# A change to a kernel

A Trainium2 kernel in raw Bass. Each change is traced through the code before it is run; then its result is given, and at the end why.

## The inputs

From the reference program:

~~~python
D_MODEL = 1024
BATCH = 1
SEQ = 512
DEPTH = 1
MIX_WIDTH = D_MODEL
MOBA_WIDTH = MIX_WIDTH // 2
MOBA_HEAD_DIM = 64
MOBA_HEADS = MOBA_WIDTH // MOBA_HEAD_DIM
MOBA_BLOCK = 256
MOBA_TOPK = 3
QUERY_CHUNK = 128
GDN_WIDTH = MIX_WIDTH - MOBA_WIDTH
GDN_HEAD_DIM = 128
GDN_HEADS = GDN_WIDTH // GDN_HEAD_DIM
GDN_CONV = 4
GDN_CHUNK = 64
IN_SPLITS = (MOBA_WIDTH,) * 4 + (GDN_WIDTH,) * 4 + (GDN_HEADS, GDN_HEADS)
IN_WIDTH = sum(IN_SPLITS)
RMS_EPS = 1e-6
NEG_INF = -1e30
A_HEADS = 4
A_DK = 128
A_DV = 128
A_CHUNK = 64
A_QK_W = A_HEADS * A_DK
A_V_W = A_HEADS * A_DV
B_HEADS = 8
B_KV_GROUPS = 2
B_HPG = B_HEADS // B_KV_GROUPS
B_HEAD_DIM = 64
B_Q_W = B_HEADS * B_HEAD_DIM
B_KV_W = B_KV_GROUPS * B_HEAD_DIM
CMP_LEN = 32
CMP_STRIDE = 16
CMP_HIDDEN = 256
SEL_LEN = 64
SEL_TOPK = 16
WINDOW = 512
Q_BLOCK = 128
FORCE_SCORE = 1e4
NEG = -1e30
ROPE_THETA = 500000.0
ROT_DIM = B_HEAD_DIM // 4
D_FF = 4 * D_MODEL
EPS = 1e-6
N_IN = int(sum(IN_SIZES))
def setup_inputs(seed=0):
    out = dict(first_inputs(seed))
    for name, value in second_inputs(seed + 1).items():
        if name != "x":
            out[name + "_2"] = value
    return out
def setup_inputs(seed=0):
    import zlib
    import numpy as np
    out = dict(_drawn_inputs(seed))
    spreads = {}
    factors = {'norm1_g_2': 5.4,
     'lb_param_2': 2.814,
     'hgrn_norm_g_2': 8.0,
     'cmp_pe_k_2': 8.0,
     'cmp_pe_v_2': 38.128,
     'cmp_w1_k_2': 2.87,
     'cmp_w2_k_2': 2.875,
     'norm2_g_2': 14.184,
     'final_g_2': 7.791}
    for name, (base, spread) in spreads.items():
        noise = np.random.default_rng([zlib.crc32(name.encode()), seed]).standard_normal(out[name].shape)
        drawn = base * np.exp(spread * noise) if base else spread * noise
        out[name] = __import__('jax').numpy.asarray(drawn.astype(out[name].dtype))
    for name, factor in factors.items():
        out[name] = (out[name] * factor).astype(out[name].dtype)
    return out
~~~

## The kernel

This version passes the check below. Parts that the changes do not touch are left out, as marked.

~~~python
from contextlib import ExitStack
import numpy as np
import concourse.bass as bass
from concourse import mybir
F32 = mybir.dt.float32
F32R = mybir.dt.float32r
I32 = mybir.dt.int32
ALU = mybir.AluOpType
ACT = mybir.ActivationFunctionType
AX = mybir.AxisListType.X
P = 128
T = 512
NT = T // P
D = 1024
KD = D // P
NC = 512
EPS = 1e-6
BIG = 1e30
H1, DH = 8, 64
HG, DG = 4, 128
# ... lines 21 to 25 left out
UPS = 4
D1_SLABS = 3
Q1_SLABS = 4
O1_SLABS = 2
# ... lines 30 to 38 left out
U_O1 = U_Q1 + UPS * Q1_SLABS
# ... lines 40 to 47 left out
SLAB_DZ = SLAB_D1 + D1_SLABS
SLAB_Q1 = SLAB_DZ + 1
SLAB_O1 = SLAB_Q1 + Q1_SLABS
SLAB_B2 = SLAB_O1 + O1_SLABS
# ... lines 52 to 107 left out
def slab_units(w):
    k, n = w.shape
    w = np.pad(w, ((0, 0), (0, NC - n))) if n < NC else w
    return w.reshape(k // (2 * P), 2, P, NC).transpose(0, 2, 1, 3).reshape(-1, P, 2 * NC)
def by_partition(v):
    return v.reshape(-1, P).T
def two_blocks(nc, units, consts, params, x, w_ba, norm_post, final_g, positions, pe_kv, w1_kv, w2_kv, out):
# ... lines 115 to 117 left out
    def sb(name, shape, dtype, at):
        return nc.alloc_sbuf_tensor_at(name, shape, dtype, offset=base + int(at * KB))
    with ctx:
# ... lines 121 to 124 left out
        SMALL = sb("small", [P, 384], F32, 14.5)
        raw = sb("w_raw", [P, RING, 2, NC], F32, 16)
        w_hi = sb("w_hi", [P, PARTS, 2, NC], F32R, 32)
        w_lo = sb("w_lo", [P, PARTS, 2, NC], F32R, 40)
        X = sb("residual", [P, NT, D], F32, 48)
        ht_hi = sb("ht_hi", [P, KD, T], F32R, 64)
        ht_lo = sb("ht_lo", [P, KD, T], F32R, 80)
        def const(name):
            a, b = CONST_COLS[name]
            return C[:, a:b]
# ... lines 135 to 137 left out
        ident = const("ident")
        PB = sb("feature_major", [P, 20, T], F32, 96)
        PA = sb("token_major", [P, 3, NT, NC], F32, 136)
        V1, Z1, DZ = PA[:, 0], PA[:, 1], PA[:, 2]
        xn = sb("normalized", [P, NT, D], F32, 160)
        wba = sb("w_ba_sb", [P, KD, 8], F32, 176)
        wba_hi = sb("w_ba_hi", [P, KD, P], F32R, 177)
        wba_lo = sb("w_ba_lo", [P, KD, P], F32R, 181)
        ba_row = sb("ba_row", [P, T], F32, 185)
        conv4 = sb("conv_sum", [P, 4, T], F32, 188)
        KM = sb("gdn_k_tok", [P, HG, NT, DG], F32, 160)
        VM = sb("gdn_v_tok", [P, HG, NT, DG], F32, 168)
        GO = sb("gdn_out", [P, NT, HG, DG], F32, 112)
        g_names = ("KT", "TG", "IB", "EG", "DEC", "AT", "INT", "QD", "KBG", "KDEC", "VB", "U", "TI", "S")
# ... lines 152 to 164 stand in the diff
        x_in = sem("x_in")
        wait_passed = sem("wait_passed")
        small_in = sem("small_in")
        raw_in = [sem(f"raw_in{j}") for j in range(RING)]
        hi_split = sem("hi_split")
# ... lines 170 to 172 left out
        acc_out = [sem(f"acc_out{b}") for b in range(4)]
# ... lines 174 to 178 left out
        class Steps:
# ... lines 180 to 186 left out
            def loop(self, count, per):
                start = self.at
                with self.eng.Fori(0, count) as i:
                    self.at = i * per + start
                    before = self.made
                    yield i
                    assert self.made - before == per, (self.made - before, per)
                self.at = start + count * per
# ... lines 195 to 201 left out
        def weight_piece(pe, unit, j, b, k0, hi, lo, slab, first, last, tokens_out):
# ... lines 203 to 205 left out
            if first:
                pe.wait_ge(acc_out[b], slab)
            for kk in range(2):
                k = k0 + kk
                cols = slice(b * P, (b + 1) * P)
                if tokens_out:
                    w = (w_hi[:, slot, kk], w_lo[:, slot, kk])
                    a = (hi[:, k, cols], lo[:, k, cols])
                    done = split_product(pe, acc[b][:], a, w, first and kk == 0, last and kk == 1)
                else:
                    w = (w_hi[:, slot, kk, cols], w_lo[:, slot, kk, cols])
                    a = (hi[:, k], lo[:, k])
                    done = split_product(pe, acc[b][:], w, a, first and kk == 0, last and kk == 1)
# ... lines 219 to 222 left out
        def weight_slab(pe, unit, hi, lo, slab, tokens_out, units=UPS, operand=None, in_turn=False):
# ... lines 224 to 226 left out
            for j, b in order:
                if operand is not None and b == 0:
                    pe.wait_ge(operand[0], operand[1] + (2 * j + 2))
                weight_piece(pe, unit + j, j, b, 2 * j, hi, lo, slab, j == 0, j == units - 1, tokens_out)
        def slab_in_pieces(pe, unit, hi, lo, slab, tokens_out):
            at = [0]
            def fill(n):
                for p in range(at[0], min(at[0] + n, 4 * UPS)):
                    j, b = divmod(p, 4)
                    weight_piece(pe, unit + j, j, b, 2 * j, hi, lo, slab, j == 0, j == UPS - 1, tokens_out)
                at[0] += n
            return fill
        def wait_bank(eng, b, slab, last_unit):
            if b < 3:
# ... lines 241 to 253 stand in the diff
            for k in range(chunks):
                act.wait_ge(flipped, count + k + 1)
                nc.scalar.activation(hi[:, k], aux[k % 4][:], ACT.Copy, scale=weight(k)).then_inc(flip_hi, 1)
        def flip_lo_part(eng, hi, lo, chunks, count, weight):
            for k in range(chunks):
                eng.wait_ge(flip_hi, count + k + 1)
# ... lines 260 to 262 left out
        FLIP1, FLIP_MIXED = 0, KD
        FLIP2 = FLIP_MIXED + KD
        FLIP_A, FLIP_B = FLIP2 + KD, FLIP2 + KD + 4
        FLIP3 = FLIP_B + 4
# ... lines 267 to 274 left out
                                                    op0=ALU.add, op1=ALU.mult))
        def small(a, n):
            return SMALL[:, a:a + n]
        ss, rstd, tmp4 = small(0, 4), small(4, 4), small(8, 4)
# ... lines 279 to 284 stand in the diff
        scored = sem("scored")
        biased = sem("biased")
        probs = sem("probs_ready")
        probs_flipped = sem("probs_flipped")
# ... lines 289 to 298 left out
        def attention_on_tensor(pe, first, B, keys, values, filler):
            with pe.Fori(0, 2) as i:
                fill = filler(i)
                def scores(n):
                    if n >= BODY:
                        return
                    pair, (h, t) = n // 8, divmod(n % 8, NT)
                    if n % 8 == 0:
                        pe.wait_ge(q_staged, i * 2 + (first // 8 + pair + 1))
# ... lines 308 to 310 left out
                    nc.tensor.matmul(B.scores[n % B.ring][:, :w], B.q_st[:, pair, t * P:(t + 1) * P],
                                     keys(i, pair, h)[:, :w], start=True, stop=True).then_inc(scored, 1)
# ... lines 313 to 321 left out
                def weigh(n):
                    pair, (h, t) = n // 8, divmod(n % 8, NT)
# ... lines 324 to 340 left out
        def attention_on_scalar(act, first, B, after_body):
            with act.Fori(0, 2) as i:
                def move(n):
                    w = (n % NT + 1) * P
                    act.wait_ge(probs_flipped, i * BODY + (first + n + 1))
                    nc.scalar.activation(B.pt[:, n % 2, :w], B.flips[n % len(B.flips)][:, :w],
                                         ACT.Copy).then_inc(probs_out, 1)
                for n in range(BODY + B.ring - 1):
                    if n < BODY:
                        w = (n % NT + 1) * P
                        act.wait_ge(biased, i * BODY + (first + n + 1))
                        nc.scalar.activation(B.pr[:, n % B.ring, :w], B.pr[:, n % B.ring, :w], ACT.Exp,
                                             scale=-1.0, bias=nmin[:, n:n + 1],
                                             accum_out=psum_[:, n:n + 1]).then_inc(probs, 1)
# ... lines 355 to 357 left out
        def attention_on_vector(eng, first, B, step, queries, bias, gate, result, after_pair, extra):
            for i in step.loop(2, (16 if gate is None else 32) + 2 * extra):
                for pair in range(2):
                    nc.vector.tensor_scalar(B.q_st[:, pair], queries(i, pair), -DH ** -0.5, None,
                                            ALU.mult).then_inc(q_staged, 1)
                def negate(n):
# ... lines 364 to 369 left out
                    nc.vector.tensor_tensor_reduce(
                        out=B.pr[:, n % B.ring, :w], in0=B.scores[n % B.ring][:, :w], in1=bias(h)[:, T - w:],
                        scale=1.0, scalar=3.0e38, op0=ALU.add, op1=ALU.min,
                        accum_out=nmin[:, n:n + 1]).then_inc(biased, 1)
                def finish(n):
                    pair, (h, t) = n // 8, divmod(n % 8, NT)
# ... lines 376 to 378 left out
                    if gate is not None:
                        op = ALU.add
                        step(nc.vector.tensor_tensor(rs8[:, n:n + 1], rs8[:, n:n + 1], gate(i, pair, h, t),
                                                     ALU.mult))
                    nc.vector.scalar_tensor_tensor(out=result(i, pair, h, t),
                                                   in0=B.values[n % len(B.values)][:, :DH],
                                                   scalar=rs8[:, n:n + 1], in1=result(i, pair, h, t),
                                                   op0=ALU.mult, op1=op).then_inc(values_used, 1)
                for n in range(BODY + B.ring):
# ... lines 388 to 394 stand in the diff
        names = ("x_squares normalized ba_split ba_product ba_row_out ba_flipped ba_tanh ba_in ba_exps "
                 "sp_log conv_done conv_silu k_padded g_flip g_copy g_square g_reduced gate_sums "
                 "gate_cols gate_exps gate_done tg_ready row_sums qk_ready e_ready dec_in dec_ready u0 "
                 "t0 t0_out masked merged x_ready x_out tx_ready solved wt_ready wn_out vn_ready vn_out "
                 "o_ready o_out o_square z_silu mixed_squares post_done go_done ").split()
        on = {n: sem(n) for n in names}
        def as_heads(bank):
            return bank[:].rearrange("p (h t) -> p h t", h=HG)
        def tile_of(buf, first, n):
            return buf[:, first:first + HG, bass.ts(n, P)]
        def heads(column):
            return column.rearrange("p (t h) -> p t h", h=HG)
        def spread(column, n):
            return column.unsqueeze(2).to_broadcast([P, HG, n])
        def each_head(table):
            return table.unsqueeze(1).to_broadcast([P, HG, table.shape[1]])
        moba_banks = Banks([aux[0], aux[1], acc[0], acc[1]], [aux[2], acc[2]], [aux[3], acc[3]], q_st1, pr1, pt1)
        PB2 = sb("feature_major_2", [P, 16, T], F32, 96)
        PA2 = sb("token_major_2", [P, 3, NT, NC], F32, 128)
        VH, AG, VSW = PA2[:, 0], PA2[:, 1], PA2[:, 2]
        YB = sb("y_b", [P, NT, NC], F32, 152)
        OA = sb("hgrn_out", [P, NT, HG, DG], F32, 152)
        hn = ("F", "LF", "KK", "B", "E", "EI", "ET", "QD", "KD", "KL", "QL", "KTM", "AM", "SS", "SQ")
# ... lines 418 to 432 left out
        vcz = sb("cmp_values", [P, 2, 4, DH], F32, 134)
# ... lines 434 to 451 left out
        mn8, sm8 = small(64, 8), small(72, 8)
        names2 = ("x2_squares normalized2 lb_in lb_tanh gate_th h_th h_f h_lf h_b h_exps h_tail h_et "
# ... lines 454 to 456 left out
                 "normalized3 square_s ffhi_s fflo_s x4_squares final_s trig_in rope_done g_silu ").split()
# ... lines 458 to 466 left out
        def hgrn_head_on_tensor(pe, h, fill):
# ... lines 468 to 472 left out
            for t in range(NT):
                a, m, z = t * P, t * P + CHUNKS, (t + 1) * P
                nc.tensor.matmul(aux[1][0:CHUNKS, a:m], HB["KD"][:, a:m], HB["QD"][:, a:m], start=True, stop=True)
                nc.tensor.matmul(aux[1][0:CHUNKS, m:z], HB["KT"][:, a:m], HB["QD"][:, m:z], start=True, stop=True)
                done = nc.tensor.matmul(aux[1][CHUNKS:P, m:z], HB["KD"][:, m:z], HB["QD"][:, m:z],
# ... lines 478 to 481 left out
            for t in range(NT - 1):
                done = nc.tensor.matmul(aux[2][:, t * P:(t + 1) * P], HB["KTM"][:, t * P:(t + 1) * P],
                                        VH[:, t, bass.ts(h, P)], start=True, stop=True)
# ... lines 485 to 487 left out
            for t in range(NT):
                o = aux[3][:, t * P:(t + 1) * P]
                done = nc.tensor.matmul(o, HB["AM"][:, t * P:(t + 1) * P], VH[:, t, bass.ts(h, P)],
                                        start=True, stop=t == 0)
                if t:
                    done = nc.tensor.matmul(o, HB["QL"][:, t * P:(t + 1) * P], HB["SS"][:, (t - 1) * P:t * P],
                                            start=False, stop=True)
# ... lines 495 to 502 stand in the diff
            for b in range(4):
                pe.wait_ge(acc_out[b], SLAB_Q2)
            for by_token in (False, True):
                with pe.Fori(2 * by_token, 2 * by_token + 2) as h:
                    fill = slab_in_pieces(pe, h * UPS + U_Q2, ht_hi, ht_lo, h + SLAB_Q2, by_token)
                    hgrn_head_on_tensor(pe, h, fill)
            pe.wait_ge(on["rope_done"], 1)
            for n, ch in enumerate(ROPED):
                if n >= 2:
                    pe.wait_ge(on["rot_used"], n - 1)
                nc.tensor.matmul(aux[n % 2][:], const("rope_swap"), PB2[:, ch], start=True,
# ... lines 514 to 534 left out
            for g in range(2):
                for hh in range(2):
                    done = nc.tensor.matmul(aux[1][:, g * DH:(g + 1) * DH], hid4[:, hh, g], w2[:, 1, hh, 0:DH],
# ... lines 538 to 557 left out
            for first, s in ((SELECTED, 0), (WINDOW, 1)):
                attention_on_tensor(
                    pe, first, branch_banks, lambda i, pair, h: kz2[:, s, h],
                    lambda i, pair, h, j: VSW[:, j, s * P + h * DH:s * P + (h + 1) * DH],
                    lambda i: slab_in_pieces(pe, i * UPS + (U_GATE + 2 * UPS * s), ht_hi, ht_lo,
                                             i + (SLAB_GATE + 2 * s), False))
# ... lines 564 to 571 stand in the diff
                                operand=(flip_lo, (FLIP_A, FLIP_B)[part]))
# ... lines 573 to 580 stand in the diff
                                operand=(flip_lo, FLIP3))
                with pe.Fori(0, 2) as n:
                    weight_slab(pe, f * U_HALF + n * FF2_UNITS + (U_FF + UPS * FF1_SLABS), ff_hi, ff_lo,
                                f * SLABS_HALF + n + (SLAB_FF + FF1_SLABS), True, units=FF2_UNITS,
                                operand=(on["fflo_s"], f * 16 + 1))
        def hgrn_head_on_scalar(act, h):
# ... lines 587 to 596 left out
            nc.scalar.activation(HB["KTM"][:], aux[0][:], ACT.Copy).then_inc(on["h_ktm"], 1)
            act.wait_ge(on["h_o"], h + 1)
            nc.scalar.activation(OA[:, :, h], aux[3][:].rearrange("p (t d) -> p t d", t=NT),
                                 ACT.Copy).then_inc(on["h_oa"], 1)
            nc.scalar.activation(HB["SQ"][:], aux[3][:], ACT.Square).then_inc(on["h_oa"], 1)
        def act_second(act):
            for t in range(NT):
                act.wait_ge(on["post_done"], t + 1)
                nc.scalar.activation(xn[:, t], X[:, t], ACT.Square,
                                     accum_out=ss[:, t:t + 1]).then_inc(on["x2_squares"], 1)
            act.dma_start(pos[:], positions).then_inc(pos_in, 16)
            flip_hi_part(act, ht_hi, KD, FLIP2, lambda k: param("norm1", k))
            with act.Fori(0, B2_SLABS) as i:
                for b in range(4):
                    wait_bank(act, b, i + SLAB_B2, i * UPS + (U_B2 + UPS - 1))
                    nc.scalar.activation(PB2[:, i * 4 + b], acc[b][:], ACT.Copy).then_inc(acc_out[b], 1)
            for b in range(4):
                wait_bank(act, b, SLAB_AI, U_AI + UPS - 1)
                nc.scalar.activation(VH[:, b], acc[b][:], ACT.Copy).then_inc(acc_out[b], 1)
# ... lines 616 to 619 left out
            for by_token in (False, True):
                with act.Fori(2 * by_token, 2 * by_token + 2) as h:
                    hgrn_head_on_scalar(act, h)
                    for b in range(4):
                        wait_bank(act, b, h + SLAB_Q2, h * UPS + (U_Q2 + UPS - 1))
                        target = PA2[:, h + -1, b] if by_token else PB2[:, h * 4 + (8 + b)]
                        nc.scalar.activation(target, acc[b][:], ACT.Copy).then_inc(acc_out[b], 1)
            for b in range(4):
                act.wait_ge(acc_out[b], SLAB_GATE)
            nc.scalar.activation(AG, AG, ACT.Silu).then_inc(on["g_silu"], 1)
            act.wait_ge(on["h_summed"], HG + 1)
# ... lines 631 to 637 left out
            for kv in range(2):
                for g in range(2):
                    src = PB2[g * DH:(g + 1) * DH, 12 + kv]
                    act.dma_start(kc2[0:DH, kv, g], src).then_inc(on["cmp_moved"], 16)
                    act.dma_start(kc2[DH:P, kv, g, 0:T - 1], src[:, 1:T]).then_inc(on["cmp_moved"], 16)
# ... lines 643 to 656 left out
            for t in range(NT):
# ... lines 658 to 660 left out
                nc.scalar.activation(pct[:].rearrange("p g q -> p (g q)"), aux[1][:, 0:2 * P],
                                     ACT.Copy).then_inc(on["c_flip_out"], 1)
                act.wait_ge(on["c_values"], t + 1)
                nc.scalar.activation(YB[:, t], aux[2][:], ACT.Copy).then_inc(on["c_out"], 1)
            for first, s, gate in ((SELECTED, 0, gate_a), (WINDOW, 1, gate_b)):
                def gates_out(i):
                    for b in range(4):
                        wait_bank(act, b, i + (SLAB_GATE + 2 * s), i * UPS + (U_GATE + 2 * UPS * s + UPS - 1))
                        alone(act)
                        nc.scalar.activation(gate[:, i * 4 + b], acc[b][:], ACT.Tanh,
                                             scale=0.5).then_inc(acc_out[b], 1)
# ... lines 672 to 679 left out
            for t in range(NT):
                act.wait_ge(acc_out[t], SLAB_FF)
                nc.scalar.activation(xn[:, t], X[:, t], ACT.Square,
                                     accum_out=ss[:, t:t + 1]).then_inc(on["x3_squares"], 1)
            flip_hi_part(act, ht_hi, KD, FLIP3, lambda k: param("norm2", k))
            with act.Fori(0, FF_HALVES) as f:
                with act.Fori(0, FF1_SLABS) as i:
                    for b in range(4):
                        act.wait_ge(on["fflo_s"], f * 16 + i * 4 + 1)
                        wait_bank(act, b, f * SLABS_HALF + i + SLAB_FF, f * U_HALF + i * UPS + (U_FF + UPS - 1))
                        nc.scalar.activation(ff_r[:, b], acc[b][:], ACT.Relu).then_inc(acc_out[b], 1)
                    for b in range(4):
                        act.wait_ge(on["square_s"], f * 16 + i * 4 + (b + 1))
                        nc.scalar.activation(ff_hi[:, i * 4 + b], ff_s[:, b], ACT.Copy).then_inc(on["ffhi_s"], 1)
            act.dma_start(fin_w[:], final_g).then_inc(fin_in, 16)
            for t in range(NT):
                act.wait_ge(acc_out[t], SLAB_FF + FF_HALVES * SLABS_HALF)
                nc.scalar.activation(xn[:, t], X[:, t], ACT.Square,
                                     accum_out=ss[:, t:t + 1]).then_inc(on["x4_squares"], 1)
        TWO_PI_PARTS = (6.28125, 2029.0 / 2 ** 20, 2 * np.pi - 6.28125 - 2029.0 / 2 ** 20)
        ROUND = 1.5 * 2 ** 23
        def dve_second(eng, step):
            V = nc.vector
            def normalize(squares, target):
# ... lines 704 to 706 left out
                for t in range(NT):
                    V.tensor_scalar(xn[:, t], X[:, t], rstd[:, t:t + 1], None, ALU.mult).then_inc(target, 1)
# ... lines 709 to 736 left out
            for b in range(4):
                eng.wait_ge(acc_out[b], SLAB_AI)
# ... lines 739 to 755 left out
                step(V.tensor_tensor(HB["KD"][:], HB["KK"][:], HB["EI"][:], ALU.mult))
# ... lines 757 to 789 left out
            eng.wait_ge(on["h_summed"], HG + 1)
# ... lines 791 to 834 left out
            for g in range(2):
                rows = slice(g * DH, (g + 1) * DH)
                step(V.tensor_copy(kcz[rows, g], aux[0][rows, g * CMP_C:(g + 1) * CMP_C]))
            for h in range(4):
                rows = slice(h * CMP_C, (h + 1) * CMP_C)
                done = V.tensor_copy(vcz[rows, :, h], aux[1][rows, 0:2 * DH].rearrange("p (g d) -> p g d", g=2))
# ... lines 841 to 844 left out
            for t in range(NT):
                hide = each_of_8(const("cmp_hide")[:, t * CMP_C:(t + 1) * CMP_C])
                keep = each_of_8(const("cmp_keep")[:, t * CMP_C:(t + 1) * CMP_C])
                eng.wait_ge(on["c_scores"], t + 1)
                step(V.scalar_tensor_tensor(out=lc[:], in0=aux[0][:, 0:256].rearrange("p (h c) -> p h c", h=8),
                                            scalar=-DH ** -0.5, in1=hide, op0=ALU.mult, op1=ALU.add))
# ... lines 851 to 862 left out
            for first, branch in ((SELECTED, 1), (WINDOW, 2)):
                eng.wait_ge(values_used, first + 1)
                attention_on_vector(
                    eng, first, branch_banks, step, lambda i, pair: PB2[:, i * 2 + (8 + pair)],
# ... lines 867 to 873 stand in the diff
                slab, unit = s * 2 + SLAB_BR, s * 4 + U_BR
                eng.wait_ge(on["mt_lo_s"], s * 4 + 1)
                for b in range(4):
                    wait_bank(eng, b, slab, unit + 1)
                    V.scalar_tensor_tensor(out=MM[:, b], in0=gate_a[:, s * 4 + b], scalar=1.0, in1=acc[b][:],
                                           op0=ALU.add, op1=ALU.mult).then_inc(acc_out[b], 1)
                for b in range(4):
                    wait_bank(eng, b, slab + 1, unit + 3)
                    V.scalar_tensor_tensor(out=TM[:, b % 2], in0=gate_b[:, s * 4 + b], scalar=1.0, in1=acc[b][:],
                                           op0=ALU.add, op1=ALU.mult).then_inc(acc_out[b], 1)
                    eng.wait_ge(acc_out[b], slab + 2)
# ... lines 885 to 889 left out
            def add_to_residual(slab, last_unit, n):
                for b in range(4):
                    wait_bank(eng, b, slab, last_unit)
                    cols = X[:, b, bass.ts(n, NC)]
                    V.tensor_tensor(cols, cols, acc[b][:], ALU.add).then_inc(acc_out[b], 1)
            with eng.Fori(0, O2_SLABS) as i:
                add_to_residual(i + SLAB_O2, i * UPS + (U_O2 + UPS - 1), i)
            normalize(on["x3_squares"], on["normalized3"])
            flip_lo_part(eng, ht_hi, ht_lo, KD, FLIP3, lambda k: param("norm2", k))
            with eng.Fori(0, FF_HALVES) as f:
                with eng.Fori(0, FF1_SLABS) as i:
                    for b in range(4):
                        eng.wait_ge(acc_out[b], f * SLABS_HALF + i + (SLAB_FF + 1))
# ... lines 903 to 907 left out
                with eng.Fori(0, 2) as n:
                    add_to_residual(f * SLABS_HALF + n + (SLAB_FF + FF1_SLABS),
                                    f * U_HALF + n * FF2_UNITS + (U_FF + UPS * FF1_SLABS + FF2_UNITS - 1), n)
            eng.wait_ge(on["x4_squares"], NT)
            eng.wait_ge(fin_in, 16)
            step(V.tensor_scalar(ss, ss, 1.0 / D, EPS, ALU.mult, ALU.add))
            rsqrt(step, ss, rstd, tmp4)
            for t in range(NT):
                V.scalar_tensor_tensor(out=xn[:, t], in0=X[:, t], scalar=rstd[:, t:t + 1], in1=fin_w[:],
                                       op0=ALU.mult, op1=ALU.mult).then_inc(on["final_s"], 1)
        def sp_rest(sp):
            rows = out.rearrange("(t p) d -> p t d", p=P)
            for t in range(NT):
                sp.wait_ge(on["final_s"], t + 1)
                sp.dma_start(rows[:, t], xn[:, t]).then_inc(stored, 16)
# ... lines 923 to 927 left out
        def _(sp):
            sp.dma_start(X[:], x.rearrange("(t p) d -> p t d", p=P)).then_inc(x_in, 16)
# ... lines 930 to 959 left out
        def delta_tile_on_tensor(pe, n, fill):
# ... lines 961 to 966 left out
            nc.tensor.matmul(aux[1][:], const("ones"), G["IB"][:], start=True, stop=True).then_inc(on["row_sums"], 1)
            per_head(aux[2], lambda h: G["KT"][:, h], lambda h: G["KT"][:, h])
            per_head(aux[3], lambda h: G["KT"][:, h],
                     lambda h: PB[:, h, bass.ts(n, P)]).then_inc(on["qk_ready"], 1)
            fill(4)
            pe.wait_ge(on["u0"], n + 1)
            for h in range(HG):
# ... lines 974 to 994 left out
            for h in range(HG):
# ... lines 996 to 1002 left out
            for h in range(HG):
# ... lines 1004 to 1006 left out
                                 start=False, stop=True)
            per_head(aux[3], lambda h: G["KDEC"][:, h], lambda h: G["VN"][:, h]).then_inc(on["o_ready"], 1)
        @block.tensor
        def _(pe):
# ... lines 1011 to 1018 stand in the diff
            for k in range(KD):
                done = split_product(pe, aux[2][:], (wba_hi[:, k], wba_lo[:, k]),
                                     (ht_hi[:, k], ht_lo[:, k]), k == 0, k == KD - 1)
            done.then_inc(on["ba_product"], 1)
# ... lines 1023 to 1029 left out
            for n in range(12):
# ... lines 1031 to 1034 left out
                for t in range(NT):
                    done = nc.tensor.transpose(aux[n % 2][:, t * P:(t + 1) * P],
                                               PB[:, n, t * P:(t + 1) * P], ident)
                done.then_inc(on["g_flip"], 1)
            pe.wait_ge(on["gate_sums"], 1)
            nc.tensor.matmul(aux[2][:, 0:16], const("tri"), gcol, start=True, stop=True)
            nc.tensor.matmul(aux[2][:, 16:32], const("ones"), gcol, start=True,
                             stop=True).then_inc(on["gate_cols"], 1)
            fill(2)
            for by_token in (False, True):
                with pe.Fori(2 * by_token, 2 * by_token + 2) as n:
                    fill = slab_in_pieces(pe, n * UPS + U_Q1, ht_hi, ht_lo, n + SLAB_Q1, by_token)
                    delta_tile_on_tensor(pe, n, fill)
            pe.wait_ge(on["k_padded"], 1)
            for b in range(4):
                pe.wait_ge(acc_out[b], SLAB_O1)
# ... lines 1051 to 1059 stand in the diff
            pe_second(pe)
        def delta_tile_on_scalar(act, n):
            act.wait_ge(on["row_sums"], n + 1)
            nc.scalar.activation(G["EG"][:], aux[0][:], ACT.Exp).then_inc(on["e_ready"], 1)
            act.wait_ge(on["dec_in"], n + 1)
            nc.scalar.activation(G["DEC"][:], G["DEC"][:], ACT.Exp).then_inc(on["dec_ready"], 1)
            act.wait_ge(on["t0"], n + 1)
            nc.scalar.activation(G["TI"][:], aux[0][:], ACT.Copy).then_inc(on["t0_out"], 1)
            for m in range(6):
                act.wait_ge(on["x_ready"], n * 6 + m + 1)
                nc.scalar.activation(G["XS"][:], aux[1][:], ACT.Copy).then_inc(on["x_out"], 1)
            act.wait_ge(on["wt_ready"], n + 1)
            nc.scalar.activation(G["WN"][:], aux[0][:], ACT.Copy, scale=-1.0).then_inc(on["wn_out"], 1)
            act.wait_ge(on["vn_ready"], n + 1)
            nc.scalar.activation(G["VN"][:], aux[1][:], ACT.Copy).then_inc(on["vn_out"], 1)
        @block.scalar
        def _(act):
            for count in (*acc_out, on["conv_silu"]):
                act.sem_inc(count, 1)
            act.wait_ge(x_in, 16)
            for t in range(NT):
                nc.scalar.activation(xn[:, t], X[:, t], ACT.Square,
                                     accum_out=ss[:, t:t + 1]).then_inc(on["x_squares"], 1)
            act.wait_ge(consts_in, 32)
            flip_hi_part(act, ht_hi, KD, FLIP1, lambda k: param("norm_pre", k))
            with act.Fori(0, D1_SLABS) as i:
                for b in range(4):
                    wait_bank(act, b, i + SLAB_D1, i * UPS + (U_D1 + UPS - 1))
                    nc.scalar.activation(PB[:, i * 4 + b], acc[b][:], ACT.Copy).then_inc(acc_out[b], 1)
                for b in range(4):
                    act.wait_ge(on["conv_done"], i * 4 + (b + 1))
                    alone(act)
                    nc.scalar.activation(PB[:, i * 4 + b], conv4[:, b], ACT.Silu).then_inc(on["conv_silu"], 1)
            act.wait_ge(on["ba_product"], 1)
            nc.scalar.activation(ba_row[0:8], aux[2][0:8, :], ACT.Copy).then_inc(on["ba_row_out"], 1)
# ... lines 1095 to 1097 left out
            nc.scalar.activation(nega, param("a_log", 0, HG), ACT.Exp).then_inc(on["ba_tanh"], 1)
# ... lines 1099 to 1101 left out
            for n in range(12):
# ... lines 1103 to 1105 left out
                if n < 4:
                    nc.scalar.activation(sq[:], aux[n % 2][:], ACT.Square).then_inc(on["g_copy"], 1)
                elif n < 8:
                    nc.scalar.activation(sq[:], aux[n % 2][:], ACT.Square).then_inc(on["g_square"], 1)
                    nc.scalar.activation(KM[:, n - 4], aux[n % 2][:], ACT.Copy).then_inc(on["g_copy"], 1)
                else:
                    nc.scalar.activation(VM[:, n - 8], aux[n % 2][:], ACT.Copy).then_inc(on["g_copy"], 1)
            for b in range(4):
                wait_bank(act, b, SLAB_DZ, U_DZ + UPS - 1)
                nc.scalar.activation(DZ[:, b], acc[b][:], ACT.Silu).then_inc(acc_out[b], 1)
# ... lines 1116 to 1120 left out
            for by_token in (False, True):
                with act.Fori(2 * by_token, 2 * by_token + 2) as n:
                    delta_tile_on_scalar(act, n)
                    for b in range(4):
                        wait_bank(act, b, n + SLAB_Q1, n * UPS + (U_Q1 + UPS - 1))
                        target = PA[:, n + -2, b] if by_token else PB[:, n * 4 + (12 + b)]
                        nc.scalar.activation(target, acc[b][:], ACT.Copy).then_inc(acc_out[b], 1)
                    act.wait_ge(on["o_out"], n + 1)
                    nc.scalar.activation(G["XS"][:], GO[:, n], ACT.Square).then_inc(on["o_square"], 1)
# ... lines 1130 to 1147 stand in the diff
            step = Steps(eng, dve)
            for count in (values_used, on["g_reduced"], on["h_summed"], on["mt_lo_s"], on["fflo_s"]):
                eng.sem_inc(count, 1)
            V = nc.vector
            def row_norm(squares, n, width):
                step(V.tensor_scalar(ss, ss, 1.0 / width, EPS, ALU.mult, ALU.add))
                rsqrt(step, ss, rstd, tmp4)
# ... lines 1155 to 1162 left out
            row_norm(ss, NT, D)
            for t in range(NT):
                V.tensor_scalar(xn[:, t], X[:, t], rstd[:, t:t + 1], None, ALU.mult).then_inc(on["normalized"], 1)
            eng.wait_ge(consts_in, 32)
            flip_lo_part(eng, ht_hi, ht_lo, KD, FLIP1, lambda k: param("norm_pre", k))
            for i in step.loop(3, 12):
                eng.wait_ge(on["conv_silu"], i * 4 + 1)
                for b in range(4):
                    eng.wait_ge(acc_out[b], i + (SLAB_D1 + 1))
                    src = PB[:, i * 4 + b]
                    taps = PAR[:, bass.ds(i * 16 + (PARAM_COLS["conv"][0] + 4 * b), 4)]
# ... lines 1174 to 1184 left out
            step(V.tensor_tensor(bv[:, :, 4:8], bv[:, :, 4:8],
                                 param("dt_bias", 0, HG).unsqueeze(1).to_broadcast([P, NT, HG]), ALU.add))
# ... lines 1187 to 1193 left out
            V.scalar_tensor_tensor(out=heads(gcol), in0=heads(gcol), scalar=-1.0,
                                   in1=nega.unsqueeze(1).to_broadcast([P, NT, HG]), op0=ALU.mult,
                                   op1=ALU.mult).then_inc(on["gate_sums"], 1)
            sums = ssq.rearrange("p (s t h) -> p s t h", s=2, h=HG)
# ... lines 1198 to 1205 left out
            step(V.tensor_scalar(c_rq, rq, DG ** -0.5, None, ALU.mult))
            eng.wait_ge(on["gate_exps"], 2)
            step(V.tensor_tensor(c_kbg, c_bk, eg, ALU.mult))
            step(V.tensor_copy(t32, aux[2][:, 0:32]))
            V.tensor_tensor(dl, t32[:, 16:32], t32[:, 0:16], ALU.subtract).then_inc(on["gate_done"], 1)
            eng.wait_ge(on["gate_exps"], 3)
            step(V.tensor_tensor(c_kdec, rk, dl, ALU.mult))
# ... lines 1213 to 1219 stand in the diff
                V.tensor_tensor(G["IB"][:], each_head(ident), spread(c_bk[:, four], P),
                                ALU.mult).then_inc(on["tg_ready"], 1)
                step(V.tensor_tensor(G["KBG"][:], KM[:, :, n], spread(c_kbg[:, four], DG), ALU.mult))
                step(V.tensor_tensor(G["KDEC"][:], KM[:, :, n], spread(c_kdec[:, four], DG), ALU.mult))
                step(V.tensor_tensor(G["VB"][:], VM[:, :, n], spread(beta[:, four], DG), ALU.mult))
                eng.wait_ge(on["qk_ready"], n + 1)
                eng.wait_ge(on["e_ready"], n + 1)
                row_decay = aux[0][:].rearrange("p (h t) -> p h t", h=HG)
                step(V.tensor_tensor(G["DEC"][:], row_decay, spread(gc_col[:, four], P), ALU.subtract))
                V.tensor_tensor(G["DEC"][:], G["DEC"][:], each_head(const("future")),
                                ALU.add).then_inc(on["dec_in"], 1)
                step(V.tensor_tensor(G["QD"][:], tile_of(PB, 0, n), G["EG"][:], ALU.mult))
                eng.wait_ge(on["dec_ready"], n + 1)
                step(V.tensor_tensor(G["DEC"][:], G["DEC"][:], spread(rk[:, four], P), ALU.mult))
# ... lines 1234 to 1236 left out
                step(V.tensor_tensor(G["MA0"][:], G["AT"][:], each_head(const("level1")), ALU.mult))
                V.tensor_tensor(G["U"][:], each_head(ident), G["MA0"][:], ALU.subtract).then_inc(on["u0"], 1)
                def mask_level(m):
                    V.tensor_tensor(G[f"MA{(m + 1) % 2}"][:], G["AT"][:], each_head(const(f"level{LEVELS[m + 1]}")),
# ... lines 1241 to 1245 left out
                for m in range(5):
                    eng.wait_ge(on["tx_ready"], n * 11 + 2 * m + 1)
                    V.tensor_tensor(G["TI"][:], G["TI"][:], as_heads(aux[2]), ALU.subtract).then_inc(on["merged"], 1)
                    eng.wait_ge(on["tx_ready"], n * 11 + 2 * m + 2)
# ... lines 1250 to 1255 stand in the diff
                step(V.tensor_tensor(G["S"][:], G["S"][:], spread(egl[:, four], DG), ALU.mult))
                step(V.tensor_tensor(G["S"][:], G["S"][:], as_heads(aux[3]), ALU.add))
                V.tensor_tensor(GO[:, n], as_heads(aux[2]), spread(c_rq[:, four], DG),
# ... lines 1259 to 1295 stand in the diff
    from concourse.bass_utils import run_bass_kernel_spmd
    a = {k: np.asarray(v) for k, v in inputs.items()}
    w, w2 = a["w_in"][0], a["w_in_2"][0]
    q2 = w2[:, 2048:2560].reshape(D, 2, 4, DH).transpose(0, 2, 1, 3).reshape(D, NC)
    kv = w2[:, 2560:3328]
    gate = w2[:, 3352:5400]
    at = lambda m, *starts: [m[:, c:c + NC] for c in starts]
    slabs = at(w, 2048, 2560, 3072, 3584, 0, 512, 1024, 1536)
    slabs += at(a["w_out"][0], 0, NC)
# ... lines 1305 to 1307 left out
    slabs += at(gate, 0, NC, D, D + NC)
    for s in range(2):
        slabs += at(a["w_br_a_2"][0], s * NC) + at(a["w_br_b_2"][0], s * NC)
    slabs += [a["w_out_2"][0][:, n:n + NC] for n in (0, NC)]
    for f in range(FF_HALVES):
        half = slice(f * FF // 2, (f + 1) * FF // 2)
        slabs += [a["w_ff1_2"][0][:, half][:, i * NC:(i + 1) * NC] for i in range(FF1_SLABS)]
        slabs += [a["w_ff2_2"][0][half, n:n + NC] for n in (0, NC)]
# ... lines 1316 to 1330 left out
    w2c = np.stack([a["cmp_w2_k_2"][0], a["cmp_w2_v_2"][0]]).reshape(2, 2, P, DH).transpose(2, 0, 1, 3)
    arrays = {
# ... lines 1333 to 1336 left out
        "w_ba": w[:, 4096:4104].reshape(KD, P, 8).transpose(1, 0, 2).reshape(P, 8 * KD),
# ... lines 1338 to 1352 left out
~~~

## The check

Each version is built for the chip and then run in the instruction-level simulator with its race detector on. The run must end, and the outputs must be finite and agree with the reference within bounds. A version can fail by a data race, a semaphore race, a deadlock, NaN or inf, wrong values, a read of memory that it has not written, or a refusal by the build. The simulator fills memory that was never written with NaN and refuses most reads of bytes that still belong to an earlier tile.

## Change 1, to the kernel above

~~~diff
--- before.py
+++ after.py
@@ -152,13 +152,13 @@
         G = {n: sb(f"gdn_{n}", [P, HG, DG], F32, 176 + 2 * i) for i, n in enumerate(g_names)}
         sq = sb("gdn_squares", [P, NT, DG], F32, 204)
         G["MA0"], G["MA1"], G["XS"], G["WN"], G["VN"] = G["TG"], G["IB"], G["EG"], G["DEC"], G["TG"]
-        kz = sb("k_padded", [P, 4, 2, T], F32, 160)
+        kz = sb("k_padded", [P, 4, 2, T], F32, 96)
         q_st1 = sb("q_staged", [P, 2, T], F32, 176)
         pr1 = sb("probs", [P, 4, T], F32, 180)
         pt1 = sb("probs_t", [P, 2, T], F32, 188)
         alibi = sb("alibi_bias", [P, 2, T], F32, 192)
         mixed = sb("mixed", [P, NT, D], F32, 96)
-        post_w = sb("norm_post_sb", [P, D], F32, 112)
+        post_w = sb("norm_post_sb", [P, D], F32, 196)
         acc = [nc.alloc_psum_tensor(f"acc{b}", [P, NC], F32) for b in range(4)]
         aux = [nc.alloc_psum_tensor(f"aux{b}", [P, NC], F32) for b in range(4)]
         consts_in = sem("consts_in")
@@ -241,13 +241,15 @@
                 eng.wait_ge(acc_ready[b], slab + 1)
             else:
                 eng.wait_ge(unit_used, last_unit + 1)
-        def flip_on_tensor(pe, source, chunks, count):
+        def flip_on_tensor(pe, source, chunks, count, tiles_ready):
             for k in range(chunks):
                 n = count + k
                 if n >= 4:
                     pe.wait_ge(flip_lo, n - 3)
                     pe.wait_ge(flip_hi, n - 3)
                 for t in range(NT):
+                    if k == 0 and tiles_ready is not None:
+                        pe.wait_ge(tiles_ready, t + 1)
                     done = nc.tensor.transpose(aux[k % 4][:, t * P:(t + 1) * P], source(t, k), ident)
                 done.then_inc(flipped, 1)
         def flip_hi_part(act, hi, chunks, count, weight):
@@ -279,6 +281,7 @@
         beta, gcol, ba, rkq, ssq = small(16, 16), small(32, 16), small(48, 32), small(80, 32), small(112, 32)
         eg, egl, dl, c_bk = small(144, 16), small(160, 16), small(176, 16), small(192, 16)
         c_kbg, c_kdec, c_rq, rk_c = small(208, 16), small(224, 16), small(240, 16), small(256, 16)
+        half_ss = small(340, 8)
         go_ss, go_rs, t32, nega = small(272, 16), small(288, 16), small(304, 32), small(336, 4)
         nmin, psum_, rs8 = small(0, 16), small(48, 16), small(80, 16)
         q_staged = sem("q_staged")
@@ -388,7 +391,7 @@
                     if n < BODY:
                         negate(n)
                         if n % 8 == 7:
-                            after_pair()
+                            after_pair(i, n // 8)
                     if n >= B.ring:
                         finish(n - B.ring)
         post_in = sem("post_in")
@@ -495,8 +498,7 @@
             done.then_inc(on["h_o"], 1)
             fill(3)
         def pe_second(pe):
-            pe.wait_ge(on["normalized2"], NT)
-            flip_on_tensor(pe, lambda t, k: xn[:, t, k * P:(k + 1) * P], KD, FLIP2)
+            flip_on_tensor(pe, lambda t, k: xn[:, t, k * P:(k + 1) * P], KD, FLIP2, on["normalized2"])
             with pe.Fori(0, B2_SLABS) as i:
                 weight_slab(pe, i * UPS + U_B2, ht_hi, ht_lo, i + SLAB_B2, False, operand=(flip_lo, FLIP2))
             weight_slab(pe, U_AI, ht_hi, ht_lo, SLAB_AI, True)
@@ -564,8 +566,8 @@
             pe.wait_ge(values_used, WINDOW + STEPS + 1)
             for b in range(4):
                 pe.wait_ge(acc_out[b], SLAB_BR)
-            flip_on_tensor(pe, lambda t, k: AG[:, t, k * P:(k + 1) * P], 4, FLIP_A)
-            flip_on_tensor(pe, lambda t, k: YB[:, t, k * P:(k + 1) * P], 4, FLIP_B)
+            flip_on_tensor(pe, lambda t, k: AG[:, t, k * P:(k + 1) * P], 4, FLIP_A, None)
+            flip_on_tensor(pe, lambda t, k: YB[:, t, k * P:(k + 1) * P], 4, FLIP_B, None)
             with pe.Fori(0, 2) as s:
                 for part, (hi, lo) in enumerate(((ya_hi, ya_lo), (yb_hi, yb_lo))):
                     weight_slab(pe, s * 4 + (U_BR + 2 * part), hi, lo, s * 2 + (SLAB_BR + part), False, units=2,
@@ -573,8 +575,7 @@
             for i in range(O2_SLABS):
                 weight_slab(pe, i * UPS + U_O2, mt_hi, mt_lo, i + SLAB_O2, True, operand=(on["mt_lo_s"], 1),
                             in_turn=i == O2_SLABS - 1)
-            pe.wait_ge(on["normalized3"], NT)
-            flip_on_tensor(pe, lambda t, k: xn[:, t, k * P:(k + 1) * P], KD, FLIP3)
+            flip_on_tensor(pe, lambda t, k: xn[:, t, k * P:(k + 1) * P], KD, FLIP3, on["normalized3"])
             with pe.Fori(0, FF_HALVES) as f:
                 with pe.Fori(0, FF1_SLABS) as i:
                     weight_slab(pe, f * U_HALF + i * UPS + U_FF, ht_hi, ht_lo, f * SLABS_HALF + i + SLAB_FF, False,
@@ -867,7 +868,7 @@
                     lambda h: const("causal"),
                     lambda i, pair, h, t: sg[:, t, bass.ds(i * 6 + (3 * pair + 12 * h + branch), 1)],
                     lambda i, pair, h, t: YB[:, t, bass.ds(i * 2 * DH + (pair * DH + 4 * DH * h), DH)],
-                    lambda: None, 0)
+                    lambda i, pair: None, 0)
             flip_lo_part(eng, ya_hi, ya_lo, 4, FLIP_A, lambda k: param("hgrn_norm"))
             flip_lo_part(eng, yb_hi, yb_lo, 4, FLIP_B, lambda k: 1.0)
             with eng.Fori(0, 2) as s:
@@ -1011,8 +1012,7 @@
             for count in (*acc_ready, scored):
                 pe.sem_inc(count, 1)
             pe.wait_ge(consts_in, 32)
-            pe.wait_ge(on["normalized"], NT)
-            flip_on_tensor(pe, lambda t, k: xn[:, t, k * P:(k + 1) * P], KD, FLIP1)
+            flip_on_tensor(pe, lambda t, k: xn[:, t, k * P:(k + 1) * P], KD, FLIP1, on["normalized"])
             with pe.Fori(0, D1_SLABS) as i:
                 weight_slab(pe, i * UPS + U_D1, ht_hi, ht_lo, i + SLAB_D1, False, operand=(flip_lo, FLIP1))
             pe.wait_ge(on["ba_split"], 2)
@@ -1051,9 +1051,9 @@
             attention_on_tensor(pe, MOBA, moba_banks, lambda i, pair, h: kz[:, i * 2 + pair, h],
                                 lambda i, pair, h, j: V1[:, j, bass.ds(i * 2 * P + (pair * P + h * DH), DH)],
                                 lambda i: lambda n: None)
-            pe.wait_ge(on["go_done"], 1)
+            pe.wait_ge(on["go_done"], NT)
             pe.wait_ge(values_used, MOBA + STEPS + 1)
-            flip_on_tensor(pe, lambda t, k: PA[:, 1 + k // 4, t, (k % 4) * P:(k % 4 + 1) * P], KD, FLIP_MIXED)
+            flip_on_tensor(pe, lambda t, k: PA[:, 1 + k // 4, t, (k % 4) * P:(k % 4 + 1) * P], KD, FLIP_MIXED, None)
             for i in range(O1_SLABS):
                 weight_slab(pe, i * UPS + U_O1, ht_hi, ht_lo, i + SLAB_O1, True, operand=(flip_lo, FLIP_MIXED),
                             in_turn=i == O1_SLABS - 1)
@@ -1130,18 +1130,16 @@
             for b in range(4):
                 act.wait_ge(acc_out[b], SLAB_O1)
             nc.scalar.activation(Z1, Z1, ACT.Silu).then_inc(on["z_silu"], 1)
+            act.wait_ge(on["o_out"], NT)
+            act.dma_start(post_w[:], norm_post).then_inc(post_in, 16)
             attention_on_scalar(act, MOBA, moba_banks, lambda i: None)
-            act.wait_ge(on["go_done"], 1)
-            act.dma_start(post_w[:], norm_post).then_inc(post_in, 16)
             flip_hi_part(act, ht_hi, KD, FLIP_MIXED, lambda k: param("gdn_norm") if k >= 4 else 1.0)
-            with act.Fori(0, O1_SLABS) as i:
+            for n in range(O1_SLABS):
                 for b in range(4):
-                    wait_bank(act, b, i + SLAB_O1, i * UPS + (U_O1 + UPS - 1))
-                    nc.scalar.activation(mixed[:, b, bass.ts(i, NC)], acc[b][:], ACT.Copy).then_inc(acc_out[b], 1)
-            for b in range(4):
-                act.wait_ge(acc_out[b], SLAB_B2)
-                nc.scalar.activation(xn[:, b], mixed[:, b], ACT.Square,
-                                     accum_out=ss[:, b:b + 1]).then_inc(on["mixed_squares"], 1)
+                    wait_bank(act, b, n + SLAB_O1, n * UPS + (U_O1 + UPS - 1))
+                    nc.scalar.activation(xn[:, b, n * NC:(n + 1) * NC], acc[b][:], ACT.Square,
+                                         accum_out=half_ss[:, 4 * n + b:4 * n + b + 1])\
+                        .then_inc(on["mixed_squares"], 1)
             act_second(act)
         @block.vector
         def _(eng):
@@ -1213,7 +1211,7 @@
             step(V.memset(G["S"][:], 0.0))
             gc_col = t32[:, 0:16]
             eng.wait_ge(on["g_copy"], 12)
-            for n in step.loop(NT, 15):
+            def delta_tile_on_vector(n, beside):
                 four = bass.ts(n, HG)
                 step(V.tensor_copy(G["KT"][:], tile_of(PB, 4, n)))
                 step(V.tensor_tensor(G["TG"][:], each_head(const("tri")), spread(gcol[:, four], P), ALU.mult))
@@ -1250,6 +1248,7 @@
                     V.tensor_tensor(G["U"][:], G["U"][:], as_heads(aux[3]), ALU.subtract).then_inc(on["merged"], 1)
                     if m < 4:
                         mask_level(m + 2)
+                    beside(m)
                 eng.wait_ge(on["tx_ready"], n * 11 + 11)
                 V.tensor_tensor(G["U"][:], G["U"][:], as_heads(aux[3]), ALU.subtract).then_inc(on["solved"], 1)
                 eng.wait_ge(on["o_ready"], n + 1)
@@ -1259,37 +1258,48 @@
                                 ALU.mult).then_inc(on["o_out"], 1)
                 eng.wait_ge(on["o_square"], n + 1)
                 step(V.tensor_reduce(go_ss[:, four], G["XS"][:], AX, ALU.add))
+            def pad_keys(m):
+                if m < 4:
+                    step(V.memset(kz[:, m], 0.0))
+                    for h in range(2):
+                        step(V.tensor_copy(kz[h * DH:(h + 1) * DH, m, h], PB[h * DH:(h + 1) * DH, 16 + m]))
+                else:
+                    step(V.tensor_copy(alibi[:, 0], const("alibi")))
+                    V.tensor_scalar(alibi[:, 1], const("alibi"), 0.5, None, ALU.mult).then_inc(on["k_padded"], 1)
+            for n in step.loop(NT - 1, 15):
+                delta_tile_on_vector(n, lambda m: None)
+            for b in range(4):
+                eng.wait_ge(acc_out[b], SLAB_Q1 + 2)
+            delta_tile_on_vector(NT - 1, pad_keys)
             step(V.tensor_scalar(go_ss, go_ss, 1.0 / DG, EPS, ALU.mult, ALU.add))
             rsqrt(step, go_ss, go_rs, t32[:, 0:16])
-            for t in range(NT):
-                step(V.tensor_tensor(GO[:, t], GO[:, t], spread(go_rs[:, t * HG:(t + 1) * HG], DG), ALU.mult))
-                done = V.tensor_tensor(DZ[:, t], DZ[:, t], GO[:, t].rearrange("p h d -> p (h d)"), ALU.mult)
-                if t < NT - 1:
-                    step(done)
-            done.then_inc(on["go_done"], 1)
-            step(V.memset(kz[:], 0.0))
-            for c in range(4):
-                for h in range(2):
-                    step(V.tensor_copy(kz[h * DH:(h + 1) * DH, c, h], PB[h * DH:(h + 1) * DH, 16 + c]))
-            step(V.tensor_copy(alibi[:, 0], const("alibi")))
-            V.tensor_scalar(alibi[:, 1], const("alibi"), 0.5, None, ALU.mult).then_inc(on["k_padded"], 1)
             eng.wait_ge(on["k_padded"], 1)
             eng.wait_ge(on["z_silu"], 1)
-            def halve_alibi():
+            def after_pair(i, pair):
                 for h in range(2):
                     step(V.tensor_scalar(alibi[:, h], alibi[:, h], 0.25, None, ALU.mult))
+                t = i * 2 + pair
+                step(V.tensor_tensor(GO[:, t], GO[:, t], spread(go_rs[:, bass.ts(t, HG)], DG), ALU.mult))
+                V.tensor_tensor(DZ[:, t], DZ[:, t], GO[:, t].rearrange("p h d -> p (h d)"),
+                                ALU.mult).then_inc(on["go_done"], 1)
             attention_on_vector(eng, MOBA, moba_banks, step, lambda i, pair: PB[:, i * 2 + (12 + pair)],
                                 lambda h: alibi[:, h], None,
                                 lambda i, pair, h, t: Z1[:, t, bass.ds(i * 2 * P + (pair * P + h * DH), DH)],
-                                halve_alibi, 2)
+                                after_pair, 3)
             flip_lo_part(eng, ht_hi, ht_lo, KD, FLIP_MIXED, lambda k: param("gdn_norm") if k >= 4 else 1.0)
-            eng.wait_ge(on["mixed_squares"], NT)
             eng.wait_ge(post_in, 16)
+            for n in range(O1_SLABS):
+                cols = slice(n * NC, (n + 1) * NC)
+                for b in range(4):
+                    eng.wait_ge(on["mixed_squares"], 4 * n + b + 1)
+                    V.tensor_tensor(mixed[:, b, cols], acc[b][:], post_w[:, cols], ALU.mult)\
+                        .then_inc(acc_out[b], 1)
+            step(V.tensor_tensor(ss, half_ss[:, 0:4], half_ss[:, 4:8], ALU.add))
             row_norm(ss, NT, D)
             for t in range(NT):
-                step(V.scalar_tensor_tensor(out=mixed[:, t], in0=mixed[:, t], scalar=rstd[:, t:t + 1],
-                                            in1=post_w[:], op0=ALU.mult, op1=ALU.mult))
-                V.tensor_tensor(X[:, t], X[:, t], mixed[:, t], ALU.add).then_inc(on["post_done"], 1)
+                eng.wait_ge(acc_out[t], SLAB_B2)
+                V.scalar_tensor_tensor(out=X[:, t], in0=mixed[:, t], scalar=rstd[:, t:t + 1], in1=X[:, t],
+                                       op0=ALU.mult, op1=ALU.add).then_inc(on["post_done"], 1)
             dve_second(eng, step)
 def kernel(**inputs):
     import concourse.bacc as bacc
~~~

### Trace

1. The diff, hunk by hunk.
 - `kz` moves from 160 to 96 KB. `post_w` moves from 112 to 196 KB.
 - `flip_on_tensor` gains `tiles_ready`, a per-tile wait on the first chunk.
 - `half_ss = small(340, 8)` is new.
 - `after_pair` takes `(i, pair)`, and the branch attention passes a matching lambda.
 - The FLIP1, FLIP2 and FLIP3 calls drop their up-front waits; the other calls pass `None`.
 - PE waits `go_done` to `NT` instead of 1.
 - ScalarE issues the `post_w` DMA after `o_out >= NT`, and squares the O1 banks straight into `xn` and `half_ss`.
 - The delta tile on VectorE becomes a function with `beside(m)`. Three tiles run in the loop; the fourth runs unrolled with `pad_keys`.
 - The output gating moves into `after_pair`, with `extra` 3.
 - The post-norm reads `acc[b]` times `post_w` into `mixed`, and adds to `X` with one fused op.

2. `kz` at 96 KB. It is 4*2*512*4 = 16 KiB, so 96 to 112, which is `PB` chunks 0 to 7. `kz[:, m]` covers chunks 2m and 2m+1. In tile 3, chunks 4 to 7 are read by the `KT` copy on VectorE. Chunks 0 to 3 are read by PE before `qk_ready` and by the `QD` step. VectorE passed `wait_ge(on["qk_ready"], n + 1)` before the level loop, so PE's reads are over when `pad_keys(0)` starts; the `KT` copy and `QD` go through `step`, which waits for each instruction, so VectorE's own reads are over too. `GO` at 112 to 120 lies outside.

3. Are chunks 16 to 19 ready? ScalarE writes them in Q1 slab 1 (`PB[:, n * 4 + (12 + b)]`, n=1). `acc_out` starts at 1 and equals slab+1 after evacuation, so slab `SLAB_Q1 + 1` gives `SLAB_Q1 + 2`, the value waited for. ScalarE reaches it after its part of tile 1, while VectorE waits after tile 2, so no cycle forms.

4. Step counts. Tiles 0 to 2 pass an empty `beside`, leaving 15 steps per trip. Tile 3 is outside `step.loop`, so its extra steps meet no assert. In the attention loop each pair makes two alibi steps and one `GO` step, 3 per pair; `16 + 2 * 3` agrees.

5. Does `post_w` at 196 to 200 strike live data? Each `G` buffer is 4*128*4 = 2 KiB at 176+2i. Index 10 is `VB` (196) and index 11 is `U` (198). The DMA follows `act.wait_ge(on["o_out"], NT)`. `o_out` of tile 3 comes after `o_ready`, which PE attaches to the last matmul of the tile. TensorE matmuls complete in program order, so reads of `VB` and `U` are over.

6. Where does `pad_keys(4)` write? `alibi` stands at 192 KB with 2*512*4 = 4 KiB, so 192 to 196. By the table of step 5, index 8 is `KBG` (192 to 194) and index 9 is `KDEC` (194 to 196). `alibi[:, 0]` is exactly `KBG` and `alibi[:, 1]` is exactly `KDEC`. In the old code these writes came after the whole tile loop and its `o_square` wait.

7. Is `KBG` dead at that point in tile 3? The order on VectorE is: steps write `KBG`, `KDEC`, `VB`; then m=0 to 4 update `TI` and `U`; `beside(4)` runs at the end of m=4; only then come `wait_ge(on["tx_ready"], n * 11 + 11)` and the subtraction that increments `solved`. ScalarE waits `wt_ready` after all six `x_ready` trips, then makes `WN` from `aux[0]` with scale -1. The PE lines reading `KBG` are left out. `WN` is the keys-times-solved-inverse factor, and `KBG` (keys times `c_kbg`, which is `c_bk` times `eg`) is the only buffer built for it, so its read follows `solved`. `KDEC`'s read is printed: the matmul with `VN` that increments `o_ready`, after `vn_out`, hence also later.

8. Effect on `KDEC`: in tile 3 its product only updates `S`, and no later tile reads `S`. The loss is harmless there. Effect on `KBG` is not harmless: `WN` of tile 3 comes from `const("alibi")`, then feeds `VN`, which feeds `GO[:, 3]`.

9. Which values stand in `alibi`? Scores use queries times `-DH ** -0.5`, the bias is added, the minimum is taken, and `Exp` runs with `scale=-1.0`. No other mask is printed on this path, while the branch attention passes `const("causal")` in the same slot. Causal hiding therefore has to be a large positive entry in the diagonal block, and `BIG = 1e30` is the printed constant. The table's definition is left out, so this is an inference. The diagonal block is columns 384 to 511, which is head 3 of `KBG`.

10. Following that: head 3 of `WN` is near 1e30 in size, `VN` adds `WN` times `S`, and `GO` for tile 3 becomes enormous. ScalarE then runs `activation(G["XS"][:], GO[:, n], ACT.Square)`. Anything beyond about 1.8e19 squares to inf in fp32. `go_ss` becomes inf and passes through `rsqrt`, whose body is left out. `after_pair` multiplies `GO` by it into `DZ`, so the last 128 tokens carry it on.

11. Is step 7 a race instead? `alibi[:, 0]` goes through `step`, precedes `solved` on VectorE, and PE reads after `solved`. The Trainium skill calls VectorE's queue strict FIFO, and `solved` rides a later engine instruction. `alibi[:, 1]` only increments `k_padded`, which the printed PE lines wait for after the tiles; its order against the `KDEC` read rests on queue order. A report there is possible, not certain.

12. The post-norm. ScalarE reads bank b and increments `mixed_squares`; VectorE waits `4 * n + b + 1` before reading the same bank, so they do not collide. VectorE alone frees it through `acc_out`, and PE's slab 1 waits for that. `half_ss` columns 340 to 348 stay within 384 and clear `nega` at 336 to 340. The last `mixed_squares` wait covers all eight sums, and `acc_out[t] >= SLAB_B2` covers both column halves of `mixed`.

13. The flips. Chunk 0 walks `tiles_ready` from 1 to 4, so chunk 1 onward finds all four tiles ready. `go_done` reaches 4 by the two trips of two pairs; tile `t = i * 2 + pair` covers 0 to 3. `go_rs` at 288 is clear of `nmin`, `psum_` and `rs8`.

14. Weighing. One fault is certain in address and order: `alibi` overwrites `KBG` before tile 3 uses it. With the mask entries it should overflow in the square and end as NaN. Finite wrong values are second, should the table or `rsqrt` stay finite, and a race report on `KDEC` third. The forecast is a failure by inf or NaN.

Verdict before the run: it produces NaN or inf (chance of passing: 6 in 100).

### Result

The version read memory that it had not written, or went out of bounds.

~~~text
RuntimeError: Attempt to read data for sbuf tensor gdn_KBG_77 (id: 34) accessed memory that's potentially conflicting with
  - alibi_bias_88 (line 119, 
~~~

## Trying a fix

Steps 6 to 8 found this fault: `gdn_KBG` in the message is `G["KBG"]`, and `alibi_bias` is the tensor written by `pad_keys(4)`. The message is cut after "line 119". The repair tried here holds both `alibi` halves back until tile 3 has used `KBG` and `KDEC`.

~~~diff
--- before.py
+++ after.py
@@ -1271,5 +1271,6 @@
             for b in range(4):
                 eng.wait_ge(acc_out[b], SLAB_Q1 + 2)
-            delta_tile_on_vector(NT - 1, pad_keys)
+            delta_tile_on_vector(NT - 1, lambda m: pad_keys(m) if m < 4 else None)
+            pad_keys(4)
             step(V.tensor_scalar(go_ss, go_ss, 1.0 / DG, EPS, ALU.mult, ALU.add))
             rsqrt(step, go_ss, go_rs, t32[:, 0:16])
~~~

Key padding stays beside the last tile's levels; only the bias copies move behind the tile's `o_ready` and `o_square` waits. The `KBG` and `KDEC` reads then precede both writes. `k_padded` still rises once, and no `step.loop` count changes. The remaining risk is a hidden fault in the new homes of `kz` and `post_w`, the spread-out gating or the direct bank squares, whose printed waits look complete. Chance of passing: 86 in 100.

The patched version passed the check.

The pass confirms that moving both `alibi` writes behind the last tile removes the refused read; the patched version was not run on a chip. The patch cures the fault: each write now follows the tile's `o_ready` wait. It gives up only the overlap of the two bias writes with the levels; the key padding keeps its place. The new homes of `kz` and `post_w` and the spread gating passed together, and no run tested one alone.

## Why change 1 failed

The deciding rule, from the check's statement and the message, is that the simulator refuses most reads of bytes that belong to another tensor. Before the change both `alibi` writes came after the whole tile loop, whose last trip waits for `o_ready` and `o_square`, so tile 3's uses of `KBG` and `KDEC` were over.

A chip would likely be harmed: tile 3 would read bias values in place of `KBG` (not run on a chip; the reading line is left out).

The trace in hindsight. The overlap was found, but the forecast named the wrong symptom: the run stopped at the refused read of `KBG`, not at inf or NaN.

Steps 6 and 7 decided it; the offsets and order hold. Step 7 inferred the reader of `KBG` from left-out lines; the message confirms a read after the `alibi` write, but the printed part names no reading line.

Step 14 is false: "The forecast is a failure by inf or NaN". The first failure is the `KBG` read, which comes before tile 3's `WN` if the reader is the product that step 7 names. Its ranking lists no refused read at all.

Steps 9 and 10 rest on an unprinted table and `rsqrt` body; the result leaves their values unsettled. Step 8 calls the `KDEC` loss harmless, which can hold for the values only: its read also meets bytes of `alibi`, and the same rule would refuse it, though the run stopped earlier. The patched version no longer overwrites `KDEC` before its read. Whether a race would be reported there, as step 11 allows, was not run.

To carry over. When work is moved into the middle of a loop body, add up the byte ranges of each buffer it writes and check that, for every buffer aliased there, the last read of the values it then holds is ordered before the write. If it is ordered after the write instead, expect this simulator, which refuses most such reads, to refuse the stale read before any wrong value spreads; if the two are not ordered at all, a data race is possible too.
